# A change to a kernel

A Trainium2 kernel in Tile. Each change is traced through the code before it is run; then its result is given, and at the end why.

## The inputs

From the reference program:

~~~python
D_MODEL = 1024
BATCH = 1
SEQ = 1024
DEPTH = 1
D_MIX = D_MODEL
D_A = D_MIX // 2
D_B = D_MIX - D_A
HEAD_DIM = 64
N_GROUPS_A = D_A // HEAD_DIM
N_GROUPS_B = D_B // HEAD_DIM
K_SHORT = 3
K_CONFORMER = 31
K_FFN = 3
D_FF = 2816
D_IN = 3 * D_A + 2 * D_B
RMS_EPS = 1e-6
LN_EPS = 1e-5
kernel_name = "hybrid_shortconv_conformer_convffn_block"
_drawn_inputs = setup_inputs
def setup_inputs(seed: int = 0) -> dict:
    key = jax.random.key(seed)
    ks = jax.random.split(key, 16)
    f32 = jnp.float32
    def nrm(k, shape, scale):
        return jax.random.normal(k, shape, f32) * scale
    return {
        "x": jax.random.normal(ks[0], (BATCH, SEQ, D_MODEL), f32),
        "norm_mix_g": 1.0 + nrm(ks[1], (DEPTH, D_MODEL), 0.05),
        "w_in": nrm(ks[2], (DEPTH, D_MODEL, D_IN), D_MODEL ** -0.5),
        "conv_a_w": nrm(ks[3], (DEPTH, K_SHORT, D_A), K_SHORT ** -0.5),
        "conv_b_w": nrm(ks[4], (DEPTH, K_CONFORMER, D_B), K_CONFORMER ** -0.5),
        "conv_b_b": nrm(ks[5], (DEPTH, D_B), 0.02),
        "ln_b_g": 1.0 + nrm(ks[6], (DEPTH, D_B), 0.05),
        "ln_b_b": nrm(ks[7], (DEPTH, D_B), 0.02),
        "w_out": nrm(ks[8], (DEPTH, D_MIX, D_MODEL), D_MIX ** -0.5),
        "norm_ffn_g": 1.0 + nrm(ks[9], (DEPTH, D_MODEL), 0.05),
        "w_gate": nrm(ks[10], (DEPTH, D_MODEL, D_FF), D_MODEL ** -0.5),
        "w_up": nrm(ks[11], (DEPTH, D_MODEL, D_FF), D_MODEL ** -0.5),
        "conv_ffn_w": nrm(ks[12], (DEPTH, K_FFN, D_FF), K_FFN ** -0.5),
        "w_down": nrm(ks[13], (DEPTH, D_FF, D_MODEL), D_FF ** -0.5),
        "norm_final_g": 1.0 + nrm(ks[14], (D_MODEL,), 0.05),
    }
def setup_inputs(seed=0):
    import zlib
    import numpy as np
    out = dict(_drawn_inputs(seed))
    spreads = {}
    factors = {'conv_b_b': 4.19, 'ln_b_b': 7.642}
    for name, (base, spread) in spreads.items():
        noise = np.random.default_rng([zlib.crc32(name.encode()), seed]).standard_normal(out[name].shape)
        drawn = base * np.exp(spread * noise) if base else spread * noise
        out[name] = __import__('jax').numpy.asarray(drawn.astype(out[name].dtype))
    for name, factor in factors.items():
        out[name] = (out[name] * factor).astype(out[name].dtype)
    return out
~~~

## The kernel

This version passes the check below. Parts that the changes do not touch are left out, as marked.

~~~python
from contextlib import ExitStack
import concourse.bass as bass
import concourse.tile as tile
from concourse import mybir
from concourse._compat import with_exitstack
F32 = mybir.dt.float32
F32R = mybir.dt.float32r
AF = mybir.ActivationFunctionType
ALU = mybir.AluOpType
PSUM = bass.MemoryType.PSUM
P = 128
S = 1024
H = 512
D = 1024
KD = D // P
D_A = 512
NJ = D_A // P
NCT = 2560 // P
NF = 2816 // P
KC = 31
RMS_EPS = 1e-6
LN_EPS = 1e-5
NCH, PPC = 3, 3
NTAIL = NF - 2 * NCH * PPC
NHEAD = 2
UPAD = 16
PIECES = [(0, 192), (192, 384), (384, 512)]
OPS = ("B11", "B21", "T1", "T2", "T4", "T3", "B22")
WB, TB, NWU = 4, 5, 8
UW = S + 2 * UPAD
G_MIX, G_FFN, G_FIN = 0, 8, 16
W_A = 24
W_B = W_A + 3 * NJ
B_B = W_B + KC * NJ
LN_G = B_B + NJ
LN_B = LN_G + NJ
W_F = LN_B + NJ
NCONST = W_F + 3 * NF
@with_exitstack
def block_kernel(ctx: ExitStack, tc, xT, win01, win, wout, wgate, wup, wdown, consts, outT):
    nc = tc.nc
    def open_pool(name, bufs, side="left", **kw):
        return tc.alloc_tile_pool(name=name, bufs=bufs, side=side, reuse_waits="tile", **kw)
    cpool = open_pool("const", 1)
    apool = open_pool("arena", 1)
    wraw = open_pool("wraw", 2)
    wspl = open_pool("wspl", WB)
    dpool = tc.alloc_tile_pool(name="dram", bufs=1, space=bass.MemoryType.DRAM)
    ps = open_pool("ps", 6, space=PSUM)
    psm = open_pool("psm", 2, space=PSUM)
    ucp = open_pool("uc", 1, side="right")
    rrp = open_pool("rr", 1, side="right")
    tmp = open_pool("tmp", TB)
    accp = open_pool("accp", 1)
    stp = open_pool("stp", 1)
    cst = cpool.tile([P, NCONST], F32, name="cst")
    ones = cpool.tile([P, P], F32, name="ones")
    ones_r = cpool.tile([P, P], F32R, name="ones_r")
    eps_r = cpool.tile([P, 1], F32, name="eps_r")
    eps_l = cpool.tile([P, 1], F32, name="eps_l")
    R = [apool.tile([P, 8, H], F32R, name=f"r{i}") for i in range(6)]
    u = ucp.tile([P, NJ * UW], F32, name="u")
    c = ucp.tile([P, NJ * S], F32, name="c")
    rr = rrp.tile([P, 2 * S], F32, name="rr")
    h1 = [(R[0], R[1]), (R[2], R[3])]
# ... lines 66 to 70 left out
    xr = ub[:2] + cb + ub[2:]
    r1, rsq = rr[:, :S], rr[:, S:]
    r2 = r1
    def f32(ap):
        return ap.bitcast(F32)
    def pool(out, a, b, op):
        nc.gpsimd.tensor_tensor(out=out, in0=a, in1=b, op=op)
    def minus(eng, out, a, b):
        eng.tensor_tensor(out=out, in0=a, in1=b, op=ALU.subtract)
    def col(i):
        return cst[:, i : i + 1]
    def half(ap, h):
        return ap[h] if isinstance(ap, list) else ap[:, h * H : h * H + H]
    def scratch(name):
        return tmp.tile([P, S], F32, tag="t", name=name)
    def psum():
        return [ps.tile([P, H], F32, tag="mm", name="mm") for _ in range(2)]
    def urgent():
        return tc.high_priority(offset=3000)
# ... lines 90 to 94 left out
    N_IN = len(order)
    order += 2 * [("out", dt) for dt in range(KD)]
    N_OUT = len(order)
    def w_src(key):
        return (win if key[0] == "in" else wout)[key[1]]
    def hilo():
        return [wspl.tile([P, D], F32R, tag=t, name=t) for t in ("whi", "wlo")]
    def load_raw(p, tag, src, n=D):
        t = p.tile([P, n], F32, tag=tag, name=tag)
        nc.sync.dma_start(t, src)
        return t
    def split(y, hi, lo, lo_eng):
        nc.scalar.activation(hi, y, AF.Copy)
        minus(lo_eng, lo, y, f32(hi))
    prepped = {}
    def prep(idx):
        raw = load_raw(wraw, "raw", w_src(order[idx]))
        hi, lo = hilo()
        split(raw, hi, lo, nc.gpsimd if idx >= 6 else nc.vector)
        prepped[idx] = tuple(t.rearrange("p (k m) -> p k m", m=P) for t in (hi, lo))
    nprep = [0]
    def get(idx, ahead=2):
        while nprep[0] <= min(idx + ahead, len(order) - 1):
            prep(nprep[0])
            nprep[0] += 1
        return prepped[idx]
    def mm3(out, whi, wlo, hi, lo, first, last):
        nc.tensor.matmul(out, whi, hi, start=first, stop=False)
        nc.tensor.matmul(out, whi, lo, start=False, stop=False)
        nc.tensor.matmul(out, wlo, hi, start=False, stop=last)
    def mm_half(pt, w, acts, h):
        for k in range(KD):
            mm3(half(pt, h), w[0][:, k, :], w[1][:, k, :], *acts(h, k), k == 0, k == KD - 1)
    def mm_both(outs, ws, acts, hook=None):
        n = len(ws)
        for k, (wh, wl) in enumerate(ws):
# ... lines 131 to 134 left out
            if hook:
                hook(k)
    def mm_tile(idx, acts, hook=None):
        whi, wlo = get(idx)
        pt = psum()
        mm_both(pt, [(whi[:, k, :], wlo[:, k, :]) for k in range(KD)], acts, hook)
        return pt
    def total_parts(a, eng):
        st = stp.tile([P, S], F32R, tag="st", name="st")
        hi, lo = st[:, :H], st[:, H:]
        nc.scalar.activation(hi, a, AF.Copy)
        minus(eng, lo, a, f32(hi))
        return hi, lo
    def total_of(hi, lo):
        m = psm.tile([P, H], F32, tag="sm", name="total")
        nc.tensor.matmul(m, ones_r, hi, start=True, stop=False)
        nc.tensor.matmul(m, ones_r, lo, start=False, stop=True)
        return m
    def total(a, eng):
        return total_of(*total_parts(a, eng))
    def rstd(m, std, out, eps, n):
        nc.scalar.activation(std, m, AF.Sqrt, bias=eps, scale=1.0 / n)
        nc.vector.reciprocal(out, std)
    def a1(h, k):
        return h1[h][0][:, k, :], h1[h][1][:, k, :]
    nc.vector.memset(eps_r, RMS_EPS)
    nc.vector.memset(eps_l, LN_EPS)
    nc.vector.memset(ones, 1.0)
    nc.vector.memset(ones_r.bitcast(F32), 1.0)
    nc.vector.memset(R[5][:, 0, :].bitcast(F32), 1.0)
    wu = psm.tile([P, H], F32, tag="sm", name="wu")
    for _ in range(NWU):
        nc.tensor.matmul(wu, ones_r, R[5][:, 0, :], start=True, stop=True)
    warm = cpool.tile([P, 1], F32, name="warm")
    nc.scalar.activation(warm, eps_r, AF.Sqrt)
    def load_h1(h, k):
        hi, lo = h1[h]
        x = xs[h][:, k, :]
        nc.scalar.activation(hi[:, k, :], x, AF.Copy, scale=col(G_MIX + k))
        nc.vector.scalar_tensor_tensor(lo[:, k, :], x, col(G_MIX + k), f32(hi[:, k, :]), ALU.mult, ALU.subtract)
    acc1 = [accp.tile([P, H], F32, tag=f"acc{h}", name=f"acc1{h}") for h in range(2)]
# ... lines 176 to 186 left out
        std = scratch("std")[:, :H]
# ... lines 188 to 190 left out
    for i in range(2):
        w01.append([wspl.tile([P, D], F32R, tag=t, name=f"{t}{i}").rearrange("p (k m) -> p k m", m=P) for t in ("whi", "wlo")])
    nprep[0] = 2
    raw01 = rr.rearrange("p (k i m) -> p k i m", i=2, m=P)
    def load_w01(a, b):
        nc.scalar.dma_start(raw01[:, a:b], win01[:, a:b])
    def split_w01(a, b):
        for i, (hi, lo) in enumerate(w01):
            nc.vector.tensor_copy(hi[:, a:b, :], raw01[:, a:b, i, :])
            minus(nc.vector, lo[:, a:b, :], raw01[:, a:b, i, :], f32(hi[:, a:b, :]))
# ... lines 201 to 213 left out
    with tc.manual_schedule(engines={nc.tensor.engine}):
# ... lines 215 to 228 left out
        def late_stat(k):
            if k == 5:
                with urgent():
                    stat_h1(1)
        pg1 = mm_tile(2, a1, late_stat)
    def uj(j, a, n):
        return u[:, j * UW + a : j * UW + a + n]
    def b_tile(j, pg, pv):
        t = scratch(f"g{j}")
        with urgent():
            for h in range(2):
                g, r = half(t, h), half(r1, h)
                nc.vector.tensor_tensor(out=g, in0=pg[h], in1=r, op=ALU.mult)
                nc.scalar.activation(g, g, AF.Sigmoid)
                pool(g, g, r, ALU.mult)
                nc.vector.tensor_tensor(out=uj(j, UPAD + h * H, H), in0=pv[h], in1=g, op=ALU.mult)
    for j in range(NJ):
        nc.gpsimd.memset(uj(j, 0, UPAD), 0.0)
        nc.gpsimd.memset(uj(j, UPAD + S, UPAD), 0.0)
    def conv_b(j, h, dve=True):
        fin = half(cb[j], h)
        acc = psm.tile([P, H], F32, tag="sm", name="cv") if dve else fin
        for k in range(KC):
            src = uj(j, UPAD + h * H + k - KC // 2, H)
            w = col(W_B + j * KC + k)
            if k == 0:
                nc.scalar.activation(acc, src, AF.Identity, scale=w, bias=col(B_B + j))
            elif not dve:
                t = accp.tile([P, H], F32, tag=f"acc{k % 2}", name="tap")
                nc.scalar.activation(t, src, AF.Copy, scale=w)
                pool(acc, acc, t, ALU.add)
            else:
                nc.vector.scalar_tensor_tensor(fin if k == KC - 1 else acc, src, w, acc, ALU.mult, ALU.add)
            yield
# ... lines 263 to 268 left out
    def late():
        return tc.high_priority(offset=-LATE)
    LATE = 1200
# ... lines 272 to 310 left out
        s, std = half(ub[2 * h], 0), half(ub[2 * h], 1)
# ... lines 312 to 326 left out
    def y_of(h, k):
        t, j = (yA, k) if k < NJ else (yB, k - NJ)
        return t[h][:, j, :], t[h][:, NJ + j, :]
    def out_mm(pt, e, w, h, ks):
        for k in ks:
            mm3(half(pt, e), w[0][:, k, :], w[1][:, k, :], *y_of(h, k), k == 0, k == KD - 1)
    x2d = dpool.tile([KD, P, S], F32, name="x2d")
    yd = {o: dpool.tile([P, NCH * PPC, H], F32, name=f"yd{o}") for o in OPS}
    ytail = dpool.tile([NTAIL, P, S], F32, name="ytail")
    def out_done(pt, dt, h, acc):
        x = half(xr[dt], h)
        with urgent():
# ... lines 339 to 349 left out
    xop = {"B11": R[2], "B21": R[3], "T1": R[0], "T4": R[4], "T3": R[1], "B22": R[5]}
    def blk(d, h):
        return half(xr[d], h)
    def norm_x(h, ds):
        for d in ds:
            nc.vector.scalar_tensor_tensor(blk(d, h), blk(d, h), col(G_FFN + d), half(r2, h), ALU.mult, ALU.mult)
    def to_op(o, d0, h):
        for i in range(4):
            split(blk(d0 + i, h), xop[o][:, i, :], xop[o][:, 4 + i, :], nc.vector)
    def diff(d0, d1, dst, eng):
        for i in range(4):
            (da, ha), (db, hb), (dd, hd) = d0, d1, dst
            eng.tensor_tensor(out=blk(dd + i, hd), in0=blk(da + i, ha), in1=blk(db + i, hb), op=ALU.subtract)
    def stat_r2(h, acc):
        std = scratch("std")[:, :H]
        rstd(total(acc, nc.vector), std, half(r2, h), eps_r, D)
    HEAD = 4
    accs2 = [accp.tile([P, H], F32, tag=f"acc{h}", name=f"acc2{h}") for h in range(2)]
    for h in range(2):
        pts, ws = {}, {}
        def start(dt):
            ws[dt] = get(N_IN + 8 * h + dt, 0 if h == 0 and dt < HEAD else 2)
            if dt % 2 == 0:
                pts[dt // 2] = psum()
# ... lines 374 to 392 left out
    def g_job(f):
        raw = load_raw(wraw, "raw", wgate[f])
        hl = hilo()
        split(raw, *hl, nc.vector)
        return raw, hl
    def w_split(src, hl):
        split(load_raw(wraw, "raw", src), *hl, nc.vector)
        return hl
# ... lines 401 to 403 left out
    g2 = g_job(2)
    def parts(hl, a, n):
        return [t[:, a : a + n * P].rearrange("p (k m) -> p k m", m=P) for t in hl]
    def g_parts(hl, n):
        return {"A11": parts(hl, 0, n), "A12": parts(hl, n * P, n)}
    class Sums:
        def __init__(self, n, eng=None):
            self.n, self.w, self.eng = n, n * P, eng or nc.gpsimd
        def sum_of(self, a, b, op):
            t = wsum.tile([P, H], F32, tag="s", name="s")[:, : self.w]
            self.eng.tensor_tensor(out=t, in0=a, in1=b, op=op)
            return t
        def first(self, g, v):
            w, h12 = self.w, hilo()
            s1 = self.sum_of(v[:, :w], v[:, w : 2 * w], ALU.add)
            self.s2 = self.sum_of(s1, g[:, :w], ALU.subtract)
            for i, s in enumerate((s1, self.s2)):
                split(s, *[t[:, i * w : i * w + w] for t in h12], nc.vector)
            return {"S1": parts(h12, 0, self.n), "S2": parts(h12, w, self.n)}
        def second(self, g, v, pool22=None, h34=None):
            w = self.w
            h22 = [pool22.tile([P, H], F32R, tag=t, name=t) for t in ("ahi", "alo")] if pool22 else hilo()
            split(v[:, w : 2 * w], *[t[:, :w] for t in h22], nc.vector)
            h34 = h34 or hilo()
            s4 = self.s2
            self.eng.tensor_tensor(out=s4, in0=g[:, w : 2 * w], in1=s4, op=ALU.subtract)
            s3 = self.sum_of(g[:, :w], v[:, :w], ALU.subtract)
            for i, s in enumerate((s3, s4)):
                split(s, *[t[:, i * w : i * w + w] for t in h34], nc.vector)
            return {"A22": parts(h22, 0, self.n), "S3": parts(h34, 0, self.n), "S4": parts(h34, w, self.n)}
    def bank(name):
        return ps.tile([P, H], F32, tag="mm", name=name)
    def bank2(name):
        return psm.tile([P, H], F32, tag="sm", name=name)
    def copy_of(b, name):
        t = cpy.tile([P, H], F32, tag="c", name=name)
        nc.scalar.activation(t, b, AF.Copy)
        return t
    class Pair:
        def __init__(self, n, x):
            self.n, self.x, self.w = n, x, {}
        def mul(self, out, s, o, first=True):
            w, n = self.w[s], self.n
            for k in range(n):
                x = self.x(o, k)
                for wz, xz in ((0, 0), (0, 1), (1, 0)):
                    nc.tensor.matmul(
                        out, w[wz][:, k, :], x[xz], start=first and k + wz + xz == 0,
                        stop=k == n - 1 and wz == 1, skip_group_check=not first)
        def m1(self, copy=True):
            self.a = bank("a")
            self.mul(self.a, "A11", "B11")
            if copy:
                with urgent():
                    self.after1()
        def m2(self):
            self.b = bank2("b")
            self.mul(self.b, "A12", "B21")
            with urgent():
                self.after2()
        def m5(self):
            self.c = bank("c")
            self.mul(self.c, "S1", "T1")
            with urgent():
                self.after5()
        def m6(self):
            self.mul(self.a, "S2", "T2", False)
            with urgent():
                self.after6()
        def m4(self):
            self.d = bank2("d")
            self.mul(self.d, "A22", "T4")
            with urgent():
                self.after4()
        def m7(self):
            self.mul(self.a, "S3", "T3", False)
            with urgent():
                self.after7()
        def m3(self):
            self.mul(self.c, "S4", "B22", False)
            with urgent():
                self.after3()
            self.done()
    ys = {}
    def tt():
        return tp.tile([P, S], F32, tag="t", name="t")
    def ff_done(f, g, v):
        cc = tt()
        w = W_F + 3 * f
        nc.scalar.activation(cc, g, AF.Copy, scale=col(w + 1))
# ... lines 494 to 500 left out
        ys[f] = cc
        if f % 2 == 0:
            return
        ye, yo, t12, t34 = ys.pop(f - 1), ys.pop(f), tt(), tt()
        pool(half(t12, 0), half(ye, 1), half(ye, 0), ALU.subtract)
        pool(half(t12, 1), half(yo, 1), half(t12, 0), ALU.subtract)
        pool(half(t34, 0), half(yo, 1), half(ye, 1), ALU.subtract)
        pool(half(t34, 1), half(t12, 1), half(yo, 0), ALU.subtract)
        for o, t, h in (("B11", ye, 0), ("B21", yo, 0), ("T1", t12, 0), ("T2", t12, 1), ("T3", t34, 0), ("T4", t34, 1), ("B22", yo, 1)):
            nc.sync.dma_start(yd[o][:, f // 2, :], half(t, h))
    class Ffn(Pair):
        def __init__(self, f):
            super().__init__(4, lambda o, k: (xop[o][:, k, :], xop[o][:, 4 + k, :]))
            self.f, self.g, self.v = f, None, None
        def add(self, out, a, b, op=ALU.add):
            nc.vector.tensor_tensor(out=out, in0=a, in1=b, op=op)
        def after1(self):
            self.a0 = copy_of(self.a, "a0")
        def after2(self):
            self.g = tt()
            self.add(half(self.g, 0), self.a0, self.b)
        def after5(self):
            pass
        def after6(self):
            self.a1 = copy_of(self.a, "a1")
        def after4(self):
            pass
        def after7(self):
            a2 = copy_of(self.a, "a2")
            self.v = tt()
            self.add(half(self.v, 1), a2, self.c)
            self.add(half(self.v, 0), a2, self.d, ALU.subtract)
        def after3(self):
            self.add(half(self.g, 1), self.a1, self.c)
        def done(self):
            ff_done(self.f, self.g, self.v)
    class FirstHeld(Ffn):
        def after2(self):
            self.add(self.a0, self.a0, self.b)
        def after5(self):
            self.g = tt()
            nc.scalar.activation(half(self.g, 0), self.a0, AF.Copy)
    class Plain:
        def __init__(self, f):
            self.f = f
            self.w = [g_parts(hl, 4) for hl in cw[f]]
        def mul(self, out, e, s, x, first):
            for k in range(4):
                hi, lo = x[:, k, :], x[:, 4 + k, :]
                w = self.w[e][s]
                for wz, xz in ((0, hi), (0, lo), (1, hi)):
                    nc.tensor.matmul(
                        out, w[wz][:, k, :], xz, start=first and k == 0 and wz == 0 and xz is hi,
                        stop=not first and k == 3 and wz == 1)
        def first(self):
            self.held = []
            for e in range(2):
                b = bank("a")
                self.mul(b, e, "A11", xop["B11"], True)
                self.mul(b, e, "A12", xop["B21"], False)
                self.held.append(copy_of(b, "a0"))
        def second_a(self):
            self.c = [bank("c") for _ in range(2)]
            for e in range(2):
                self.mul(self.c[e], e, "A11", xop["B12"], True)
        def second_b(self):
            for e in range(2):
                self.mul(self.c[e], e, "A12", xop["B22"], False)
        def finish(self):
            out = []
            for e in range(2):
                t = tt()
                nc.scalar.activation(half(t, 0), self.held[e], AF.Copy)
                nc.scalar.activation(half(t, 1), self.c[e], AF.Copy)
                out.append(t)
            ff_done(self.f, *out)
    fp = [FirstHeld(f) if f == NHEAD else Ffn(f) for f in range(NF)]
    plain = [Plain(f) for f in range(NHEAD)]
    def raw_u(f):
        return load_raw(rup, "up", wup[f])
    def ff_prep(f):
        raw, hl = g_job(f)
        fp[f].w.update(g_parts(hl, 4))
        up, s = raw_u(f), Sums(4)
        fp[f].w.update(s.first(raw, up))
        fp[f].w.update(s.second(raw, up, a22p))
    V = nc.vector
    p2 = fp[NHEAD]
    p2.w.update(g_parts(g2[1], 4))
    with tc.manual_schedule(engines={nc.tensor.engine, V.engine}):
        with urgent():
            hl = total_parts(accs2[1], V)
        b = bank("a")
        plain[0].mul(b, 0, "A11", xop["B11"], True)
        with urgent():
            std = scratch("std")[:, :H]
            rstd(total_of(*hl), std, half(r2, 1), eps_r, D)
            norm_x(1, range(4))
        for p in (stp, accp, tmp):
            p.release()
        wsum = open_pool("wsum", 3)
        rup = open_pool("rup", 1)
        cpy = open_pool("cpy", 5)
        plain[0].mul(b, 0, "A12", xop["B21"], False)
        plain[0].held = [copy_of(b, "a0")]
        b = bank("a")
        plain[0].mul(b, 1, "A11", xop["B11"], True)
        plain[0].mul(b, 1, "A12", xop["B21"], False)
        plain[0].held.append(copy_of(b, "a0"))
        with urgent():
            norm_x(1, range(4, KD))
        rrp.release()
        xo6 = open_pool("xo6", 1)
        xop["T2"] = xop["B12"] = xo6.tile([P, 8, H], F32R, name="xt2")
        with urgent():
# ... lines 616 to 619 left out
        up2, s2 = raw_u(NHEAD), Sums(4, V)
        p2.w.update(s2.first(g2[0], up2))
        with urgent():
            diff((0, 1), (0, 0), (0, 0), V)
            to_op("T1", 0, 0)
        p2.m2()
        plain[0].second_a()
        plain[0].second_b()
        with urgent():
            diff((4, 1), (0, 0), (0, 0), V)
            diff((0, 0), (4, 0), (4, 0), V)
            diff((4, 1), (0, 1), (0, 1), V)
            to_op("T3", 0, 1)
            to_op("T4", 4, 0)
        plain[1].second_a()
        with urgent():
            to_op("T2", 0, 0)
        p2.w.update(s2.second(g2[0], up2))
        plain[1].second_b()
    ucp.release()
    a22p = open_pool("a22", 2, side="right")
    tp = open_pool("t", 6, side="right")
    with tc.manual_schedule(engines={nc.tensor.engine}):
        for p in plain:
            p.finish()
        for f in range(NHEAD, NF):
            p = fp[f]
            if f + 1 < NF:
                ff_prep(f + 1)
            if f > NHEAD:
                p.m1()
                fp[f - 1].m3()
                p.m2()
            p.m5()
            p.m6()
            p.m4()
            p.m7()
        fp[-1].m3()
    xo6.release()
    tp.release()
    xrp = open_pool("xr", 1, side="right")
    xd = [xrp.tile([P, 2, S], F32, name=f"xd{i}") for i in (3, 2, 1, 0)][::-1]
    rup2 = open_pool("rup2", 1)
    ysp = open_pool("ys", 2)
    W3 = PPC * P
    rblocks = [R[i][:, j, :] for i in (2, 3, 0, 4, 1, 5) for j in range(8)]
    def xblock(o, k, z):
        return rblocks[OPS.index(o) * 2 * PPC + z * PPC + k]
    def stage(src):
        t = ysp.tile([P, H], F32, tag="ys", name="ys")
        nc.sync.dma_start(t, src)
        return t
    def load_ops(ch, ops):
        for o in ops:
            for k in range(PPC):
                split(stage(yd[o][:, ch * PPC + k, :]), xblock(o, k, 0), xblock(o, k, 1), nc.vector)
    def load_d(p, tag, d, ch):
        t = p.tile([P, 2 * W3], F32, tag=tag, name=tag)
        f0 = 2 * PPC * ch
        for e in range(2):
            nc.sync.dma_start(
                t[:, e * W3 : e * W3 + W3].rearrange("p (f m) -> p f m", m=P),
                wdown[d, :, f0 : f0 + 2 * PPC].rearrange("p (f e) m -> p e f m", e=2)[:, e])
        return t
    w34 = [R[5][:, 2 + 3 * e : 5 + 3 * e, :].rearrange("p b t -> p (b t)") for e in range(2)]
    class Down(Pair):
        def __init__(self, ch, dp):
            super().__init__(PPC, lambda o, k: (xblock(o, k, 0), xblock(o, k, 1)))
            self.ch, self.dp, self.e = ch, dp, dp % 2
        def prep1(self):
            self.raw = load_d(wraw, "raw", 2 * self.dp, self.ch)
            hl = [t[:, : 2 * W3] for t in hilo()]
            split(self.raw, *hl, nc.vector)
            self.w.update(g_parts(hl, PPC))
        def prep2(self):
            self.up = load_d((rup, rup2)[self.e], "up", 2 * self.dp + 1, self.ch)
            self.s = Sums(PPC)
            self.w.update(self.s.first(self.raw, self.up))
        def prep3(self):
            t = w34[self.e]
            self.w.update(self.s.second(self.raw, self.up, a22p, (t[:, : 2 * W3], t[:, 2 * W3 :])))
        def out(self, m, h):
            return half(xd[self.dp][:, m, :], h)
        def add(self, m, h, b, op=ALU.add):
            nc.vector.tensor_tensor(out=self.out(m, h), in0=self.out(m, h), in1=b, op=op)
        def add_copy(self, m, h, t):
            pool(self.out(m, h), self.out(m, h), t, ALU.add)
        def after1(self):
            self.add_copy(0, 0, copy_of(self.a, "a0"))
        def after2(self):
            self.add(0, 0, self.b)
        def after5(self):
            self.add(1, 1, self.c)
        def after6(self):
            self.add(0, 1, self.a)
        def after4(self):
            self.add(1, 0, self.d, ALU.subtract)
        def after7(self):
            a2 = copy_of(self.a, "a2")
            self.add_copy(1, 1, a2)
            self.add_copy(1, 0, a2)
        def after3(self):
            self.add(0, 1, self.c)
        def done(self):
            pass
    couples = [[Down(ch, 2 * i + e) for e in range(2)] for ch in range(NCH) for i in range(2)]
    def down_prep(i):
        for p in couples[i]:
            p.prep1()
        for p in couples[i]:
            p.prep2()
    def load_xd(dp):
        for e in range(2):
            nc.sync.dma_start(xd[dp][:, e, :], x2d[2 * dp + e])
    with tc.manual_schedule(engines={nc.tensor.engine}):
        load_ops(0, OPS[:3])
        load_xd(0)
        down_prep(0)
        load_ops(0, OPS[3:])
        for dp in range(1, KD // 2):
            load_xd(dp)
        for i, pair in enumerate(couples):
            ch = pair[0].ch
            for p in pair:
                p.m1()
            if i:
                for p in couples[i - 1]:
                    p.m3()
            if ch and i % 2 == 0:
                load_ops(ch, OPS[-1:])
            for p in pair:
                p.prep3()
            if i + 1 < len(couples):
                down_prep(i + 1)
            for step in ("m2", "m5", "m6", "m4", "m7"):
                for p in pair:
                    getattr(p, step)()
            if i % 2 and ch + 1 < NCH:
                load_ops(ch + 1, OPS[:-1])
    free = rblocks[:16]
    def yblock(h, i, z):
        return free[h * 8 + 2 * i + z]
    def load_tail(h):
        for i in range(NTAIL):
            split(stage(ytail[i, :, h * H : h * H + H]), yblock(h, i, 0), yblock(h, i, 1), nc.vector)
    tw = {}
    def tail_prep(dp):
        hl = hilo()
        for e in range(2):
            d = 2 * dp + e
            raw = wraw.tile([P, NTAIL * P], F32, tag="raw", name="rawt")
            nc.sync.dma_start(raw.rearrange("p (f m) -> p f m", m=P), wdown[d, :, NF - NTAIL :])
            a = e * NTAIL * P
            sl = [t[:, a : a + NTAIL * P] for t in hl]
            split(raw, *sl, nc.vector)
            tw[d] = parts(sl, 0, NTAIL)
    def tail_mm(b, d, h):
        for i in range(NTAIL):
            mm3(b, tw[d][0][:, i, :], tw[d][1][:, i, :], yblock(h, i, 0), yblock(h, i, 1), i == 0, i == NTAIL - 1)
# ... lines 779 to 781 left out
    with tc.manual_schedule(engines={nc.tensor.engine}):
        for d in range(2):
            b0.append(bank("y"))
            tail_mm(b0[d], d, 0)
        for p in couples[-1]:
            p.m3()
    load_tail(1)
    for p in (ysp, rup2, cpy, rup, wsum):
        p.release()
    tq = open_pool("tq", 4)
    acc3 = open_pool("acc3", 1)
    st3 = open_pool("st3", 1)
    xf = [xd[d // 2][:, d % 2, :] for d in range(KD)]
    rf = acc3.tile([P, S], F32, name="rf")
    def scr(name):
        return tq.tile([P, S], F32, tag="t", name=name)
    accs = [acc3.tile([P, H], F32, name=f"acc3{h}") for h in range(2)]
    def total3_parts(a):
        st = st3.tile([P, S], F32R, tag="st", name="st")
        split(a, st[:, :H], st[:, H:], nc.vector)
        return st[:, :H], st[:, H:]
    def total3(hi, lo):
        m = bank2("total")
        nc.tensor.matmul(m, ones_r, hi, start=True, stop=False)
        nc.tensor.matmul(m, ones_r, lo, start=False, stop=True)
        return m
    def scale(d, h):
        x = half(xf[d], h)
        nc.scalar.activation(x, x, AF.Copy, scale=col(G_FIN + d))
    def done(b, d, h):
        x = half(xf[d], h)
        nc.vector.tensor_tensor(out=x, in0=b, in1=x, op=ALU.add)
        sq = scr("sq")[:, :H] if d else accs[h]
        nc.scalar.activation(sq, x, AF.Square)
        if d:
            nc.vector.tensor_tensor(out=accs[h], in0=accs[h], in1=sq, op=ALU.add)
    def fin(d, h, a, b, eng):
        x = xf[d][:, h * H + a : h * H + b]
        eng.tensor_tensor(out=x, in0=x, in1=rf[:, h * H + a : h * H + b], op=ALU.mult)
    def store(dp, h, a, b):
        src = xd[dp][:, :, h * H + a : h * H + b]
        nc.sync.dma_start(outT[2 * dp : 2 * dp + 2, :, h * H + a : h * H + b].rearrange("k p t -> p k t"), src)
    with tc.manual_schedule(engines={nc.tensor.engine}):
        for d in range(KD):
            if d >= 2:
                if d % 2 == 0:
# ... lines 828 to 832 left out
    with tc.manual_schedule(engines={e.engine for e in (nc.tensor, nc.vector, nc.scalar, nc.gpsimd)}):
        for d in range(KD - 1):
            b = bank("y")
            tail_mm(b, d, 1)
            if d == 1:
                m0 = total3(*hp)
            done(b, d, 1)
            scale(d, 1)
            if d == 0:
                hp = total3_parts(accs[0])
            if d == 1:
                std = scr("std")[:, :H]
                nc.scalar.activation(std, m0, AF.Sqrt, bias=eps_r, scale=1.0 / D)
            if d == 2:
                nc.vector.reciprocal(rf[:, :H], std)
                for dd in range(KD):
                    fin(dd, 0, 0, H, nc.gpsimd)
                    if dd % 2:
                        store(dd // 2, 0, 0, H)
        last = bank("y")
        tail_mm(last, KD - 1, 1)
        x = half(xf[KD - 1], 1)
        sq, std = scr("sq")[:, :H], scr("std")[:, :H]
        ms = []
        for a, b in PIECES:
            nc.vector.tensor_tensor(out=x[:, a:b], in0=last[:, a:b], in1=x[:, a:b], op=ALU.add)
            nc.vector.tensor_tensor(out=sq[:, a:b], in0=x[:, a:b], in1=x[:, a:b], op=ALU.mult)
            m = bank("total")
            nc.tensor.matmul(m[:, a:b], ones, accs[1][:, a:b], start=True, stop=False)
            nc.tensor.matmul(m[:, a:b], ones, sq[:, a:b], start=False, stop=True)
            ms.append(m)
        for (a, b), m in zip(PIECES, ms):
# ... lines 865 to 867 left out
            nc.vector.reciprocal(rf[:, H + a : H + b], std[:, a:b])
            for d0, eng in ((0, nc.vector), (4, nc.gpsimd)):
                for d in range(d0, d0 + 4):
                    fin(d, 1, a, b, eng)
                for dp in (d0 // 2, d0 // 2 + 1):
                    store(dp, 1, a, b)
    for p in (st3, acc3, tq, xrp, a22p, psm, ps, dpool, wspl, wraw, apool, cpool):
        p.release()
def kernel(**inputs):
    import numpy as np
    import concourse.bacc as bacc
    from concourse.bass_utils import run_bass_kernel_spmd
    a = {k: np.asarray(v) for k, v in inputs.items()}
    def cols(w, n):
        return w.reshape(KD, P, n, P).transpose(2, 1, 0, 3).reshape(n, P, D)
    def per(v, n):
        return v.reshape(n, P).T
    def taps(w, n):
        return w.reshape(-1, n, P).transpose(2, 1, 0).reshape(P, -1)
    win = cols(a["w_in"][0], NCT)
    arrays = {
        "xT": a["x"][0].T.reshape(KD, P, 2, H).transpose(2, 1, 0, 3),
        "win01": win[[16, 12]].reshape(2, P, KD, P).transpose(1, 2, 0, 3),
        "win": win,
        "wout": cols(a["w_out"][0], KD),
        "wgate": cols(a["w_gate"][0], NF),
        "wup": cols(a["w_up"][0], NF),
        "wdown": a["w_down"][0].reshape(NF, P, KD, P).transpose(2, 1, 0, 3),
        "consts": np.concatenate(
            [
                per(a["norm_mix_g"][0], KD),
                per(a["norm_ffn_g"][0], KD),
                per(a["norm_final_g"], KD),
                taps(a["conv_a_w"][0], NJ),
                taps(a["conv_b_w"][0], NJ),
                per(a["conv_b_b"][0], NJ),
                per(a["ln_b_g"][0], NJ),
                per(a["ln_b_b"][0], NJ),
                taps(a["conv_ffn_w"][0], NF),
            ],
            axis=1,
        ),
    }
    arrays = {k: np.ascontiguousarray(v) for k, v in arrays.items()}
    nc = bacc.Bacc("TRN2", target_bir_lowering=False, num_devices=1)
    args = [nc.dram_tensor(k, v.shape, F32, kind="ExternalInput").ap() for k, v in arrays.items()]
    out = nc.dram_tensor("outT", (KD, P, S), F32, kind="ExternalOutput").ap()
    with tile.TileContext(nc, schedule_with_timeline_sim=True) as tc:
        block_kernel(tc, *args, out)
    r = run_bass_kernel_spmd(nc, [arrays], core_ids=[0])
    y = r.results[0]["outT"].reshape(D, S).T
    return np.ascontiguousarray(y)[None]
~~~

## The check

Each version is built for the chip and then run in the instruction-level simulator with its race detector on. The run must end, and the outputs must be finite and agree with the reference within bounds. A version can fail by a data race, a semaphore race, a deadlock, NaN or inf, wrong values, a read of memory that it has not written, or a refusal by the build. The simulator fills memory that was never written with NaN and refuses most reads of bytes that still belong to an earlier tile. Tile gives a tile its slot at its first write; tiles of one tag take their slots in the order in which the code first writes them, while other ready work may be reordered; a deadlock over slots is found when the kernel is built. The race detector takes semaphore waits and drains, with what follows from them, as order. Queue order serves between TensorE's matmuls and transposes, except in the row-tile case below; on another engine it does not order a compute instruction's write after an earlier compute instruction's read, whatever the distance. It also counts as data races, when nothing orders them, two engines on one PSUM bank and 32-partition quadrant, reads included; two matmuls from different row tiles of one tiling mode into one bank and quadrant; and two Pool instructions in which different Q7 cores both read or both write the same 16 partitions, the cores being counted from each operand's start partition. A wait on an engine's compute instruction covers its earlier compute instructions. Most reads of SBUF or PSUM bytes last written under another tensor's name are refused, padding included.

## Change 1, to the kernel above

~~~diff
--- before.py
+++ after.py
@@ -25,9 +25,9 @@
 NHEAD = 2
 UPAD = 16
 PIECES = [(0, 192), (192, 384), (384, 512)]
-OPS = ("B11", "B21", "T1", "T2", "T4", "T3", "B22")
+OPS = ("B11", "T2", "B21", "T3", "T1", "T4", "B22")
 WB, TB, NWU = 4, 5, 8
-UW = S + 2 * UPAD
+UW = S + UPAD
 G_MIX, G_FFN, G_FIN = 0, 8, 16
 W_A = 24
 W_B = W_A + 3 * NJ
@@ -54,12 +54,12 @@
     accp = open_pool("accp", 1)
     stp = open_pool("stp", 1)
     cst = cpool.tile([P, NCONST], F32, name="cst")
-    ones = cpool.tile([P, P], F32, name="ones")
     ones_r = cpool.tile([P, P], F32R, name="ones_r")
+    ones = ones_r.bitcast(F32)
     eps_r = cpool.tile([P, 1], F32, name="eps_r")
     eps_l = cpool.tile([P, 1], F32, name="eps_l")
     R = [apool.tile([P, 8, H], F32R, name=f"r{i}") for i in range(6)]
-    u = ucp.tile([P, NJ * UW], F32, name="u")
+    u = ucp.tile([P, NJ * UW + UPAD], F32, name="u")
     c = ucp.tile([P, NJ * S], F32, name="c")
     rr = rrp.tile([P, 2 * S], F32, name="rr")
     h1 = [(R[0], R[1]), (R[2], R[3])]
@@ -160,7 +160,6 @@
     nc.vector.memset(eps_r, RMS_EPS)
     nc.vector.memset(eps_l, LN_EPS)
     nc.vector.memset(ones, 1.0)
-    nc.vector.memset(ones_r.bitcast(F32), 1.0)
     nc.vector.memset(R[5][:, 0, :].bitcast(F32), 1.0)
     wu = psm.tile([P, H], F32, tag="sm", name="wu")
     for _ in range(NWU):
@@ -244,7 +243,7 @@
                 nc.vector.tensor_tensor(out=uj(j, UPAD + h * H, H), in0=pv[h], in1=g, op=ALU.mult)
     for j in range(NJ):
         nc.gpsimd.memset(uj(j, 0, UPAD), 0.0)
-        nc.gpsimd.memset(uj(j, UPAD + S, UPAD), 0.0)
+    nc.gpsimd.memset(uj(NJ, 0, UPAD), 0.0)
     def conv_b(j, h, dve=True):
         fin = half(cb[j], h)
         acc = psm.tile([P, H], F32, tag="sm", name="cv") if dve else fin
@@ -409,28 +408,26 @@
     class Sums:
         def __init__(self, n, eng=None):
             self.n, self.w, self.eng = n, n * P, eng or nc.gpsimd
-        def sum_of(self, a, b, op):
-            t = wsum.tile([P, H], F32, tag="s", name="s")[:, : self.w]
-            self.eng.tensor_tensor(out=t, in0=a, in1=b, op=op)
-            return t
+        def op(self, i, a, b, op):
+            self.eng.tensor_tensor(out=self.t[:, i * self.w : (i + 1) * self.w], in0=a, in1=b, op=op)
+        def both(self, hl):
+            split(self.t, *[t[:, : 2 * self.w] for t in hl], nc.vector)
+            return parts(hl, 0, self.n), parts(hl, self.w, self.n)
         def first(self, g, v):
-            w, h12 = self.w, hilo()
-            s1 = self.sum_of(v[:, :w], v[:, w : 2 * w], ALU.add)
-            self.s2 = self.sum_of(s1, g[:, :w], ALU.subtract)
-            for i, s in enumerate((s1, self.s2)):
-                split(s, *[t[:, i * w : i * w + w] for t in h12], nc.vector)
-            return {"S1": parts(h12, 0, self.n), "S2": parts(h12, w, self.n)}
+            w = self.w
+            self.t = wsum.tile([P, S], F32, tag="s", name="s")[:, : 2 * w]
+            self.op(0, v[:, :w], v[:, w : 2 * w], ALU.add)
+            self.op(1, self.t[:, :w], g[:, :w], ALU.subtract)
+            s1, s2 = self.both(hilo())
+            return {"S1": s1, "S2": s2}
         def second(self, g, v, pool22=None, h34=None):
             w = self.w
             h22 = [pool22.tile([P, H], F32R, tag=t, name=t) for t in ("ahi", "alo")] if pool22 else hilo()
             split(v[:, w : 2 * w], *[t[:, :w] for t in h22], nc.vector)
-            h34 = h34 or hilo()
-            s4 = self.s2
-            self.eng.tensor_tensor(out=s4, in0=g[:, w : 2 * w], in1=s4, op=ALU.subtract)
-            s3 = self.sum_of(g[:, :w], v[:, :w], ALU.subtract)
-            for i, s in enumerate((s3, s4)):
-                split(s, *[t[:, i * w : i * w + w] for t in h34], nc.vector)
-            return {"A22": parts(h22, 0, self.n), "S3": parts(h34, 0, self.n), "S4": parts(h34, w, self.n)}
+            self.op(1, g[:, w : 2 * w], self.t[:, w : 2 * w], ALU.subtract)
+            self.op(0, g[:, :w], v[:, :w], ALU.subtract)
+            s3, s4 = self.both(h34 or hilo())
+            return {"A22": parts(h22, 0, self.n), "S3": s3, "S4": s4}
     def bank(name):
         return ps.tile([P, H], F32, tag="mm", name=name)
     def bank2(name):
@@ -471,8 +468,7 @@
             with urgent():
                 self.after6()
         def m4(self):
-            self.d = bank2("d")
-            self.mul(self.d, "A22", "T4")
+            self.mul(self.a, "A22", "T4", False)
             with urgent():
                 self.after4()
         def m7(self):
@@ -505,7 +501,7 @@
         pool(half(t12, 0), half(ye, 1), half(ye, 0), ALU.subtract)
         pool(half(t12, 1), half(yo, 1), half(t12, 0), ALU.subtract)
         pool(half(t34, 0), half(yo, 1), half(ye, 1), ALU.subtract)
-        pool(half(t34, 1), half(t12, 1), half(yo, 0), ALU.subtract)
+        pool(half(t34, 1), half(yo, 0), half(t12, 1), ALU.subtract)
         for o, t, h in (("B11", ye, 0), ("B21", yo, 0), ("T1", t12, 0), ("T2", t12, 1), ("T3", t34, 0), ("T4", t34, 1), ("B22", yo, 1)):
             nc.sync.dma_start(yd[o][:, f // 2, :], half(t, h))
     class Ffn(Pair):
@@ -519,17 +515,20 @@
         def after2(self):
             self.g = tt()
             self.add(half(self.g, 0), self.a0, self.b)
-        def after5(self):
-            pass
         def after6(self):
             self.a1 = copy_of(self.a, "a1")
+        def after7(self):
+            self.a2 = copy_of(self.a, "a2")
+            self.v1()
+        def after5(self):
+            self.v1()
+        def v1(self):
+            self.n57 = getattr(self, "n57", 0) + 1
+            if self.n57 == 2:
+                self.v = tt()
+                self.add(half(self.v, 1), self.a2, self.c)
         def after4(self):
-            pass
-        def after7(self):
-            a2 = copy_of(self.a, "a2")
-            self.v = tt()
-            self.add(half(self.v, 1), a2, self.c)
-            self.add(half(self.v, 0), a2, self.d, ALU.subtract)
+            nc.scalar.activation(half(self.v, 0), self.a, AF.Copy)
         def after3(self):
             self.add(half(self.g, 1), self.a1, self.c)
         def done(self):
@@ -540,6 +539,7 @@
         def after5(self):
             self.g = tt()
             nc.scalar.activation(half(self.g, 0), self.a0, AF.Copy)
+            self.v1()
     class Plain:
         def __init__(self, f):
             self.f = f
@@ -585,28 +585,27 @@
         fp[f].w.update(s.first(raw, up))
         fp[f].w.update(s.second(raw, up, a22p))
     V = nc.vector
-    p2 = fp[NHEAD]
+    p2, p3 = fp[NHEAD], fp[NHEAD + 1]
     p2.w.update(g_parts(g2[1], 4))
     with tc.manual_schedule(engines={nc.tensor.engine, V.engine}):
         with urgent():
             hl = total_parts(accs2[1], V)
         b = bank("a")
         plain[0].mul(b, 0, "A11", xop["B11"], True)
+        plain[0].mul(b, 0, "A12", xop["B21"], False)
+        b1 = bank("a")
+        plain[0].mul(b1, 1, "A11", xop["B11"], True)
         with urgent():
             std = scratch("std")[:, :H]
             rstd(total_of(*hl), std, half(r2, 1), eps_r, D)
             norm_x(1, range(4))
         for p in (stp, accp, tmp):
             p.release()
-        wsum = open_pool("wsum", 3)
+        wsum = open_pool("wsum", 2)
         rup = open_pool("rup", 1)
         cpy = open_pool("cpy", 5)
-        plain[0].mul(b, 0, "A12", xop["B21"], False)
-        plain[0].held = [copy_of(b, "a0")]
-        b = bank("a")
-        plain[0].mul(b, 1, "A11", xop["B11"], True)
-        plain[0].mul(b, 1, "A12", xop["B21"], False)
-        plain[0].held.append(copy_of(b, "a0"))
+        plain[0].mul(b1, 1, "A12", xop["B21"], False)
+        plain[0].held = [copy_of(b, "a0"), copy_of(b1, "a0")]
         with urgent():
             norm_x(1, range(4, KD))
         rrp.release()
@@ -627,7 +626,7 @@
         plain[0].second_b()
         with urgent():
             diff((4, 1), (0, 0), (0, 0), V)
-            diff((0, 0), (4, 0), (4, 0), V)
+            diff((4, 0), (0, 0), (4, 0), V)
             diff((4, 1), (0, 1), (0, 1), V)
             to_op("T3", 0, 1)
             to_op("T4", 4, 0)
@@ -639,40 +638,45 @@
     ucp.release()
     a22p = open_pool("a22", 2, side="right")
     tp = open_pool("t", 6, side="right")
+    last = [fp[-2], fp[-1]]
     with tc.manual_schedule(engines={nc.tensor.engine}):
         for p in plain:
             p.finish()
-        for f in range(NHEAD, NF):
+        ff_prep(NHEAD + 1)
+        p2.m5()
+        p2.m6()
+        p3.m1()
+        p2.m7()
+        p3.m2()
+        p2.m4()
+        p2.m3()
+        ff_prep(NHEAD + 2)
+        p3.m6()
+        p3.m5()
+        p3.m7()
+        fp[NHEAD + 2].m1()
+        p3.m4()
+        for f in range(NHEAD + 2, NF - 2):
             p = fp[f]
-            if f + 1 < NF:
-                ff_prep(f + 1)
-            if f > NHEAD:
+            ff_prep(f + 1)
+            if f > NHEAD + 2:
                 p.m1()
-                fp[f - 1].m3()
-                p.m2()
+            fp[f - 1].m3()
+            p.m6()
+            p.m2()
+            p.m7()
             p.m5()
-            p.m6()
             p.m4()
-            p.m7()
-        fp[-1].m3()
-    xo6.release()
-    tp.release()
-    xrp = open_pool("xr", 1, side="right")
-    xd = [xrp.tile([P, 2, S], F32, name=f"xd{i}") for i in (3, 2, 1, 0)][::-1]
-    rup2 = open_pool("rup2", 1)
-    ysp = open_pool("ys", 2)
     W3 = PPC * P
-    rblocks = [R[i][:, j, :] for i in (2, 3, 0, 4, 1, 5) for j in range(8)]
+    rblocks = [R[i][:, j, :] for i in (2, 3, 1, 0, 4, 5) for j in range(8)]
     def xblock(o, k, z):
         return rblocks[OPS.index(o) * 2 * PPC + z * PPC + k]
-    def stage(src):
-        t = ysp.tile([P, H], F32, tag="ys", name="ys")
-        nc.sync.dma_start(t, src)
-        return t
-    def load_ops(ch, ops):
-        for o in ops:
-            for k in range(PPC):
-                split(stage(yd[o][:, ch * PPC + k, :]), xblock(o, k, 0), xblock(o, k, 1), nc.vector)
+    def load_split(hi, lo, src):
+        nc.sync.dma_start(f32(lo), src)
+        split(f32(lo), hi, lo, nc.vector)
+    def load_op(ch, o):
+        for k in range(PPC):
+            load_split(xblock(o, k, 0), xblock(o, k, 1), yd[o][:, ch * PPC + k, :])
     def load_d(p, tag, d, ch):
         t = p.tile([P, 2 * W3], F32, tag=tag, name=tag)
         f0 = 2 * PPC * ch
@@ -699,25 +703,23 @@
             t = w34[self.e]
             self.w.update(self.s.second(self.raw, self.up, a22p, (t[:, : 2 * W3], t[:, 2 * W3 :])))
         def out(self, m, h):
-            return half(xd[self.dp][:, m, :], h)
+            return half(xf[2 * self.dp + m], h)
         def add(self, m, h, b, op=ALU.add):
             nc.vector.tensor_tensor(out=self.out(m, h), in0=self.out(m, h), in1=b, op=op)
         def add_copy(self, m, h, t):
             pool(self.out(m, h), self.out(m, h), t, ALU.add)
         def after1(self):
             self.add_copy(0, 0, copy_of(self.a, "a0"))
+        def after6(self):
+            self.add(0, 1, self.a)
         def after2(self):
             self.add(0, 0, self.b)
+        def after7(self):
+            self.add(1, 1, self.a)
         def after5(self):
             self.add(1, 1, self.c)
-        def after6(self):
-            self.add(0, 1, self.a)
         def after4(self):
-            self.add(1, 0, self.d, ALU.subtract)
-        def after7(self):
-            a2 = copy_of(self.a, "a2")
-            self.add_copy(1, 1, a2)
-            self.add_copy(1, 0, a2)
+            self.add(1, 0, self.a)
         def after3(self):
             self.add(0, 1, self.c)
         def done(self):
@@ -728,40 +730,77 @@
             p.prep1()
         for p in couples[i]:
             p.prep2()
-    def load_xd(dp):
-        for e in range(2):
-            nc.sync.dma_start(xd[dp][:, e, :], x2d[2 * dp + e])
+    def load_xd(d):
+        nc.sync.dma_start(xf[d], x2d[d])
+    STEPS = (("m6", "T2"), ("m2", "B21"), ("m7", "T3"), ("m5", "T1"), ("m4", "T4"))
     with tc.manual_schedule(engines={nc.tensor.engine}):
-        load_ops(0, OPS[:3])
-        load_xd(0)
+        ff_prep(NF - 1)
+        for p in last:
+            p.m1()
+        fp[NF - 3].m3()
+        load_op(0, "B11")
+        for p in last:
+            p.m6()
+        xo6.release()
+        rup2 = open_pool("rup2", 1)
+        xlp = open_pool("xl", 1)
+        xd2 = xlp.tile([P, S], F32, name="xd2")
+        xd0 = xlp.tile([P, 2, S], F32, name="xd0")
+        for p in last:
+            p.m2()
+        load_op(0, "T2")
+        for p in last:
+            p.m7()
+        load_op(0, "B21")
+        load_op(0, "T3")
         down_prep(0)
-        load_ops(0, OPS[3:])
-        for dp in range(1, KD // 2):
-            load_xd(dp)
+        for d in range(2):
+            nc.sync.dma_start(xd0[:, d, :], x2d[d])
+        for p in last:
+            p.m5()
+        load_op(0, "T1")
+        nc.sync.dma_start(xd2, x2d[2])
+        for p in last:
+            p.m4()
+        load_op(0, "T4")
+        for p in last:
+            p.m3()
+        load_op(0, "B22")
+    tp.release()
+    xrp = open_pool("xr", 1, side="right")
+    xd3 = xrp.tile([P, S], F32, name="xd3")
+    xdr = [xrp.tile([P, 2, S], F32, name=f"xr{i}") for i in range(2)]
+    xf = [xd0[:, 0, :], xd0[:, 1, :], xd2, xd3] + [t[:, e, :] for t in xdr for e in range(2)]
+    with tc.manual_schedule(engines={nc.tensor.engine}):
+        for d in range(3, KD):
+            load_xd(d)
         for i, pair in enumerate(couples):
             ch = pair[0].ch
+            reload = i % 2 and ch + 1 < NCH
             for p in pair:
                 p.m1()
             if i:
                 for p in couples[i - 1]:
                     p.m3()
+            if reload:
+                load_op(ch + 1, "B11")
             if ch and i % 2 == 0:
-                load_ops(ch, OPS[-1:])
+                load_op(ch, "B22")
             for p in pair:
                 p.prep3()
             if i + 1 < len(couples):
                 down_prep(i + 1)
-            for step in ("m2", "m5", "m6", "m4", "m7"):
+            for step, o in STEPS:
                 for p in pair:
                     getattr(p, step)()
-            if i % 2 and ch + 1 < NCH:
-                load_ops(ch + 1, OPS[:-1])
+                if reload:
+                    load_op(ch + 1, o)
     free = rblocks[:16]
     def yblock(h, i, z):
         return free[h * 8 + 2 * i + z]
     def load_tail(h):
         for i in range(NTAIL):
-            split(stage(ytail[i, :, h * H : h * H + H]), yblock(h, i, 0), yblock(h, i, 1), nc.vector)
+            load_split(yblock(h, i, 0), yblock(h, i, 1), ytail[i, :, h * H : h * H + H])
     tw = {}
     def tail_prep(dp):
         hl = hilo()
@@ -786,24 +825,14 @@
         for p in couples[-1]:
             p.m3()
     load_tail(1)
-    for p in (ysp, rup2, cpy, rup, wsum):
-        p.release()
-    tq = open_pool("tq", 4)
-    acc3 = open_pool("acc3", 1)
-    st3 = open_pool("st3", 1)
-    xf = [xd[d // 2][:, d % 2, :] for d in range(KD)]
-    rf = acc3.tile([P, S], F32, name="rf")
+    rf = rup.tile([P, S], F32, tag="up", name="rf")
     def scr(name):
-        return tq.tile([P, S], F32, tag="t", name=name)
-    accs = [acc3.tile([P, H], F32, name=f"acc3{h}") for h in range(2)]
-    def total3_parts(a):
-        st = st3.tile([P, S], F32R, tag="st", name="st")
-        split(a, st[:, :H], st[:, H:], nc.vector)
-        return st[:, :H], st[:, H:]
-    def total3(hi, lo):
+        return cpy.tile([P, H], F32, tag="c", name=name)
+    acc3 = wsum.tile([P, S], F32, tag="s", name="acc")
+    accs = [half(acc3, h) for h in range(2)]
+    def total3(a):
         m = bank2("total")
-        nc.tensor.matmul(m, ones_r, hi, start=True, stop=False)
-        nc.tensor.matmul(m, ones_r, lo, start=False, stop=True)
+        nc.tensor.matmul(m, ones, a, start=True, stop=True)
         return m
     def scale(d, h):
         x = half(xf[d], h)
@@ -811,7 +840,7 @@
     def done(b, d, h):
         x = half(xf[d], h)
         nc.vector.tensor_tensor(out=x, in0=b, in1=x, op=ALU.add)
-        sq = scr("sq")[:, :H] if d else accs[h]
+        sq = scr("sq") if d else accs[h]
         nc.scalar.activation(sq, x, AF.Square)
         if d:
             nc.vector.tensor_tensor(out=accs[h], in0=accs[h], in1=sq, op=ALU.add)
@@ -819,8 +848,13 @@
         x = xf[d][:, h * H + a : h * H + b]
         eng.tensor_tensor(out=x, in0=x, in1=rf[:, h * H + a : h * H + b], op=ALU.mult)
     def store(dp, h, a, b):
-        src = xd[dp][:, :, h * H + a : h * H + b]
-        nc.sync.dma_start(outT[2 * dp : 2 * dp + 2, :, h * H + a : h * H + b].rearrange("k p t -> p k t"), src)
+        cols = slice(h * H + a, h * H + b)
+        if dp == 1:
+            for d in (2, 3):
+                nc.sync.dma_start(outT[d, :, cols], xf[d][:, cols])
+            return
+        src = (xd0, None, *xdr)[dp][:, :, cols]
+        nc.sync.dma_start(outT[2 * dp : 2 * dp + 2, :, cols].rearrange("k p t -> p k t"), src)
     with tc.manual_schedule(engines={nc.tensor.engine}):
         for d in range(KD):
             if d >= 2:
@@ -835,13 +869,11 @@
             b = bank("y")
             tail_mm(b, d, 1)
             if d == 1:
-                m0 = total3(*hp)
+                m0 = total3(accs[0])
             done(b, d, 1)
             scale(d, 1)
-            if d == 0:
-                hp = total3_parts(accs[0])
             if d == 1:
-                std = scr("std")[:, :H]
+                std = scr("std")
                 nc.scalar.activation(std, m0, AF.Sqrt, bias=eps_r, scale=1.0 / D)
             if d == 2:
                 nc.vector.reciprocal(rf[:, :H], std)
@@ -852,7 +884,7 @@
         last = bank("y")
         tail_mm(last, KD - 1, 1)
         x = half(xf[KD - 1], 1)
-        sq, std = scr("sq")[:, :H], scr("std")[:, :H]
+        sq, std = scr("sq"), scr("std")
         ms = []
         for a, b in PIECES:
             nc.vector.tensor_tensor(out=x[:, a:b], in0=last[:, a:b], in1=x[:, a:b], op=ALU.add)
@@ -871,7 +903,7 @@
                     fin(d, 1, a, b, eng)
                 for dp in (d0 // 2, d0 // 2 + 1):
                     store(dp, 1, a, b)
-    for p in (st3, acc3, tq, xrp, a22p, psm, ps, dpool, wspl, wraw, apool, cpool):
+    for p in (xlp, rup2, cpy, rup, wsum, xrp, a22p, psm, ps, dpool, wspl, wraw, apool, cpool):
         p.release()
 def kernel(**inputs):
     import numpy as np
~~~

### Trace

1. The hunks, in diff order.
 - `OPS` reordered; `UW = S + UPAD`; `u` is `NJ * UW + UPAD` wide.
 - `ones` becomes a bitcast of `ones_r`, and one memset goes.
 - The right pad of `u` is now one memset at `uj(NJ, 0, UPAD)`.
 - `Sums` uses one `[P, S]` tile of tag "s", with one `split` over both halves.
 - `m4` accumulates into `self.a`; T4 changes sign in `ff_done` and in `diff`.
 - `Ffn` gets `v1`, run by both `after5` and `after7`.
 - The head block uses two banks `b`, `b1`; `wsum` has 2 bufs.
 - The FFN steps are reordered; features 20 and 21 (`last`) run as a pair.
 - `rblocks` is reordered; operands are loaded in place (`load_split`); `xd` becomes `xd0`, `xd2`, `xd3`, `xdr`.
 - The tail takes `rf`, scratch and `accs` from `rup`, `cpy` and `wsum`.

2. Padding of `u`. UW = 1040. The right pad of j is columns 1040(j+1) to 1040(j+1)+15, which is the left pad of j+1. For j = 3 that is 4160..4175, inside 4176 columns, written by `uj(NJ, 0, UPAD)`. The conv's last read (h = 1, k = 30) ends at 1040j + 16 + 512 + 15 + 512 = 1040j + 1055. It is covered by those memsets.

3. `ones`. `nc.vector.memset(ones, 1.0)` now writes the bytes that `ones_r` names. It is one tensor under a bitcast, as the removed memset was, so the warm-up matmuls have a writer before them.

4. Signs. T4 becomes B21 − T2, in `pool(half(t34, 1), half(yo, 0), half(t12, 1), ALU.subtract)` and in `diff((4, 0), (0, 0), (4, 0), V)`. The old result was a2 − A22·(T2 − B21); the new one is a2 + A22·(B21 − T2), the same value. It needs a to hold M1 + M6 + M7 before m4. Orders: p2 is m5, m6, m7, m4; p3 is m6, m5, m7, m4; the loop is m6, m2, m7, m5, m4. `after7` copies a before m4 adds to it. `self.v` exists once m5 and m7 have both run, which precedes m4 in all three. The algebra holds.

5. Space, since the pools are packed. Constants: 238·4 padded to 960, `ones_r` 512, three small tiles 96, together 1568 bytes. Left side: arena 98304, `wraw` 8192, `wspl` 32768, `wsum` 8192, `rup` 4096, `cpy` 10240, `xo6` 16384, together 178176. While `ucp` is open: u 16704 + c 16384 = 33088. The total is 212832, against about 208 KiB. Later `a22p` 8192 and `tp` 24576 give 212512. Both fit. `rup2` 3072 + `xl` 12288 = 15360 replace `xo6`; `xr` 20480 replaces `tp`. No refusal for space is seen.

6. Weight slots: can tag whi/wlo deadlock? `wspl = open_pool("wspl", WB)` with WB = 4. Each `ff_prep(f)` makes three `hilo()` pairs: g(f) in `g_job` (A11, A12; free after m1 and m2), S(f) in `first` (S1, S2; free after m5 and m6), and H(f) in `second` (S3, S4; free after m7 and m3). A22 comes from `a22p`.
 First trips: g3 takes a slot freed by `plain[1].second_b()`, S3 the one freed by p2.m6, H3 the one freed by p3.m2. g4 comes after p2.m4, S4 after p2.m3, H4 after p3.m5. `fp[NHEAD + 2].m1()` stands after p3.m7, so each need follows its release.

7. Middle trip f = 10. At m1(10) the live tiles are H9, g10, S10, H10, exactly four. Next on the PE is `fp[f - 1].m3()`, which frees H9. m2 frees g10 and m5/m6 free S10 before m1(11) needs g11. The loop closes, with no slot spare.

8. Last trips. At f = 19 the loop body calls `ff_prep(20)`, writing g20, S20, H20. By the end of that trip's m4, H18, g19 and S19 are free, but H19 is live because 19.m3 has not been issued. The four slots therefore hold H19, g20, S20, H20. Then comes:
 `ff_prep(NF - 1)`
 `for p in last:` / `p.m1()`
 `fp[NF - 3].m3()`
 The first hilo of `ff_prep(21)` is g21, the fifth tile. Which slot can it take? H19 goes after 19.m3; g20 after 20.m2; S20 after 20.m5; H20 after 20.m3. All four stand behind 21.m1 on the tensor engine, which is under `tc.manual_schedule(engines={nc.tensor.engine})` and so follows the written order. 21.m1 reads g21 ("A11"). Hence 21.m1 waits for g21, g21 waits for a slot, and the slot waits for 19.m3 behind 21.m1.

9. Could H20 take its slot after g21 instead? Tiles of one tag are first written in code order, and `fp[f].w.update(s.second(raw, up, a22p))` for 20 precedes `g_job(21)`. So no.
 Even with H19 free, `for p in last: p.m6()` needs S21 while g20, S20, H20 and g21 are live. g20 is freed only at 20.m2, behind 21.m6. That is a second cycle of five on four. `WB` is not changed anywhere in the diff.

10. PSUM in the same stretch: c of 19, two a's, later two c's, at most five "mm" banks of six. `bank2("b")` uses two "sm" banks, one for each of `last`. `a22p` has two slots; that of 19 is free after 19.m4, and 21's follows it. PSUM and `a22p` add nothing to the cycle.

11. Operand reuse. Six blocks per op: B11 is R2[0..5]; T2 is R2[6..7] and R3[0..3]; B21 is R3[4..7] and R1[0..1]; T3 is R1[2..7]; T1 is R0[0..5]; T4 is R0[6..7] and R4[0..3]; B22 is R4[4..7] and R5[0..1]. `w34` uses R5[2..7], disjoint from these. Each `load_op(0, …)` follows the steps that last read its old R tiles: T2 after both m2, B21 after both m7. The order is consistent. Load_split's `f32(lo)` is written by the DMA before the activation reads it.

12. Tail: `rf`, the "c" scratch and `accs` are written before their first reads in the printed lines. `xl` and `rup2` are released in stack order. The partly omitted `b_tile`, `ff_done` and `out_done` do not bear on step 8.

13. Weighing: the algebra, padding, space and operand reuse close. The slot cycle at 21.m1 does not depend on timing: five weight tiles must be live in a four-slot tag, with the release behind the waiter on an engine in fixed order. A deadlock over slots is found at build, before any numeric result. The forecast is a deadlock at `last`'s `m1`.

Verdict before the run: it deadlocks (chance of passing: 5 in 100).

### Result

The version deadlocked.

~~~text
DeadlockException: Deadlock detected!
Tile whi_5330 (needed by I-5332, InstActivation from kernel.py::107) is waiting for a slot of tag 'whi' (without tag= or offset=, a tile's tag is its name) of pool 'wspl' (bufs=4); all of that tag's slots are held by whi_5072, whi_5196, whi_5205, whi_5215.
Tile raw_5541 (needed by I-5542, InstDMACopy from kernel.py::684) is waiting for a slot of tag 'raw' (without tag= or offset=, a tile's tag is its name) of pool 'wraw' (bufs=2); all of that tag's slots are held by raw_5328, raw_5534.
Tile up_5548 (needed by I-5549, InstDMACopy from kernel.py::684) is waiting for a slot of tag 'up' (without tag= or offset=, a tile's tag is its name) of pool 'rup' (bufs=1); all of that tag's slots are held by up_5334.
If the tiles on a line above must be live at the same time, raise bufs= for their tag or give some of them another tag.
  line 947, in kernel: with tile.TileContext(nc, schedule_with_timeline_sim=True) as tc:
~~~

## Trying a fix

Step 8 found it: `whi_5330` is the high half of g21, and `whi_5072`, `whi_5196`, `whi_5205`, `whi_5215` are H19, g20, S20, H20. The pair order puts 21.m1 before 19.m3. The raw and up lines follow behind g21. Feature 20 must run in the loop's order.

~~~diff
--- before.py
+++ after.py
@@ -639,5 +639,5 @@
     a22p = open_pool("a22", 2, side="right")
     tp = open_pool("t", 6, side="right")
-    last = [fp[-2], fp[-1]]
+    last = [fp[-1]]
     with tc.manual_schedule(engines={nc.tensor.engine}):
         for p in plain:
@@ -657,5 +657,5 @@
         fp[NHEAD + 2].m1()
         p3.m4()
-        for f in range(NHEAD + 2, NF - 2):
+        for f in range(NHEAD + 2, NF - 1):
             p = fp[f]
             ff_prep(f + 1)
@@ -735,8 +735,7 @@
     STEPS = (("m6", "T2"), ("m2", "B21"), ("m7", "T3"), ("m5", "T1"), ("m4", "T4"))
     with tc.manual_schedule(engines={nc.tensor.engine}):
-        ff_prep(NF - 1)
         for p in last:
             p.m1()
-        fp[NF - 3].m3()
+        fp[NF - 2].m3()
         load_op(0, "B11")
         for p in last:
~~~

Trip 20 repeats the loop: g21 follows 19.m3, S21 follows 20.m2, H21 follows 20.m5, each before its reader. The four tiles of `down_prep(0)` take the slots of H20, g21, S21 and H21, all freed before the first couple. Operand loads stay behind feature 21's last reads. No space is added, and both cycles of step 9 vanish. A fault in the unrun tail or in left-out lines remains the main risk. Chance of passing: 85 in 100.

The patched version passed the check.

The run confirms that the slot cycle is gone within the check; the patched version was not run on a chip. The patch cures the fault and gives up the pairing of features 20 and 21; no other printed place needs mending. "Feature 20 must run in the loop's order" is too strong: 19.m3 before 21.m1 and 20.m2 before 21.m6 would also break both cycles. "Both cycles of step 9": the first stands in step 8.

## Why change 1 failed

The deciding rule is Tile's: a tile takes its slot at its first write, in code order within a tag, and the tensor engine keeps the written order under `tc.manual_schedule`. A step that needs a new tile must therefore come after the release it depends on. Before the change, `fp[f - 1].m3()` and all of a feature's own steps but `m3` came before the next feature's `m1`, up to the last feature, so four slots sufficed.

On a chip. The build stops while the instructions are being ordered, so no program exists and nothing reaches a chip.

The trace in hindsight. The verdict before the run was right. Step 8 decided it: the slots "hold H19, g20, S20, H20" and every release follows 21.m1. Step 9's second cycle, "`p.m6()` needs S21 while g20, S20, H20 and g21 are live", is real in the failing order (not run, as the first cycle stops the build); the patched version lacks it, because all of 20's steps but m3 now precede 21.m1.

Step 2, "The conv's last read" at "1040j + 1055": that is the end one past it. The last column read is 1040j + 1054, so coverage stands. The byte sums of step 5 recount to 212832 and 212512. Step 12 counts `b_tile` among the partly omitted functions; it is printed in full, and nothing turns on it. Its claim for the "c" scratch "in the printed lines" is also too wide: the last `std` is read by `nc.vector.reciprocal(rf[:, H + a : H + b], std[:, a:b])`, and no printed line writes it, so its write must stand in the left-out lines. The patched version's pass, which keeps the remaining changes, settles the sign, space and block-reuse doubts of steps 4, 5 and 11 for the check.

To carry over. When a change regroups matmul steps on an engine held to written order, list for each weight tile the step that last reads it, and check that each step needing a new tile comes after enough releases for that tag's bufs, especially where the steady loop hands over to a paired last stretch.
